# A change to a kernel

A Trainium2 kernel in Tile. Each change is traced through the code before it is run; then its result is given, and at the end why.

## The inputs

From the reference program:

~~~python
D_MODEL = 1024
BATCH = 1
SEQ = 512
DEPTH = 2
GRID_W = 64
CTX_LEN = 256
N_MIXERS = 2
NORM_EPS = 1e-6
ATTN_HEADS = 16
ATTN_KV_HEADS = 4
HEAD_DIM = D_MODEL // ATTN_HEADS
ATTN_GROUP = ATTN_HEADS // ATTN_KV_HEADS
Q_WIDTH = ATTN_HEADS * HEAD_DIM
KV_WIDTH = ATTN_KV_HEADS * HEAD_DIM
QKV_WIDTH = Q_WIDTH + 2 * KV_WIDTH
AXIS_DIM = HEAD_DIM // 2
ROPE_THETA = 10000.0
Q_BLOCK = 128
HGRN_WIDTH = D_MODEL
HGRN_EXPAND = 128
HGRN_HEADS = HGRN_WIDTH // HGRN_EXPAND
HGRN_DK = HGRN_EXPAND
HGRN_DV = HGRN_WIDTH // HGRN_HEADS
HGRN_CHUNK = 64
FFN_HIDDEN = ((8 * D_MODEL // 3 + 255) // 256) * 256
N_ATTN_LAYERS = (DEPTH + 1) // 2
N_HGRN_LAYERS = DEPTH // 2
kernel_name = 'hybrid_gqa_hgrn2_adaln_prefix_dit'
_drawn_inputs = setup_inputs
def setup_inputs(seed: int = 0) -> dict:
    key = jax.random.key(seed)
    ks = jax.random.split(key, 19)
    D = D_MODEL
    def nrm(k, shape, scale):
        return jax.random.normal(k, shape, jnp.float32) * scale
    return {
        'x': nrm(ks[0], (BATCH, SEQ, D), 1.0),
        'c': nrm(ks[1], (BATCH, D), 1.0),
        'ctx': nrm(ks[2], (BATCH, CTX_LEN, D), 1.0),
        'c_ctx': nrm(ks[3], (D,), 1.0),
        'ada_w': nrm(ks[4], (DEPTH, D, 6 * D), 0.5 * D ** -0.5),
        'ada_b': nrm(ks[5], (DEPTH, 6 * D), 0.02),
        'norm_mix_w': 1.0 + nrm(ks[6], (DEPTH, D), 0.05),
        'norm_ffn_w': 1.0 + nrm(ks[7], (DEPTH, D), 0.05),
        'attn_w_qkv': nrm(ks[8], (N_ATTN_LAYERS, D, QKV_WIDTH), D ** -0.5),
        'attn_q_norm': 1.0 + nrm(ks[9], (N_ATTN_LAYERS, HEAD_DIM), 0.05),
        'attn_k_norm': 1.0 + nrm(ks[10], (N_ATTN_LAYERS, HEAD_DIM), 0.05),
        'attn_w_o': nrm(ks[11], (N_ATTN_LAYERS, Q_WIDTH, D), Q_WIDTH ** -0.5),
        'hgrn_w_in': nrm(ks[12], (N_HGRN_LAYERS, D, 5 * HGRN_WIDTH), D ** -0.5),
        'hgrn_lb_logits': nrm(ks[13], (DEPTH, HGRN_WIDTH), 0.5),
        'hgrn_out_norm': 1.0 + nrm(ks[14], (N_HGRN_LAYERS, HGRN_WIDTH), 0.05),
        'hgrn_w_o': nrm(ks[15], (N_HGRN_LAYERS, HGRN_WIDTH, D), HGRN_WIDTH ** -0.5),
        'ffn_w_in': nrm(ks[16], (DEPTH, D, 2 * FFN_HIDDEN), D ** -0.5),
        'ffn_w_out': nrm(ks[17], (DEPTH, FFN_HIDDEN, D), FFN_HIDDEN ** -0.5),
        'final_norm_w': 1.0 + nrm(ks[18], (D,), 0.05),
    }
def setup_inputs(seed=0):
    import zlib
    import numpy as np
    out = dict(_drawn_inputs(seed))
    spreads = {}
    factors = {'ctx': 3.822,
     'norm_mix_w': 3.68,
     'attn_q_norm': 8.0,
     'attn_k_norm': 8.0,
     'hgrn_out_norm': 7.002,
     'norm_ffn_w': 3.188}
    for name, (base, spread) in spreads.items():
        noise = np.random.default_rng([zlib.crc32(name.encode()), seed]).standard_normal(out[name].shape)
        drawn = base * np.exp(spread * noise) if base else spread * noise
        out[name] = __import__('jax').numpy.asarray(drawn.astype(out[name].dtype))
    for name, factor in factors.items():
        out[name] = (out[name] * factor).astype(out[name].dtype)
    return out
~~~

## The kernel

This version passes the check below. Parts that the changes do not touch are left out, as marked.

~~~python
from contextlib import ExitStack
import concourse.bass as bass
import concourse.tile as tile
from concourse import mybir
from concourse.masks import make_identity
from concourse._compat import with_exitstack
F32 = mybir.dt.float32
F32R = mybir.dt.float32r
U8 = mybir.dt.uint8
AF = mybir.ActivationFunctionType
ALU = mybir.AluOpType
AX = mybir.AxisListType
PSUM = bass.MemoryType.PSUM
DRAM = bass.MemoryType.DRAM
P = 128
D = 1024
KT = D // P
NL = 512
NC = 256
T = NL + NC
NT = T // P
NLT = NL // P
EPS = 1e-6
HEADS = 16
KVH = 4
HD = 64
HID = 2816
HT = HID // P
GH = 8
PARTS = [(0, 8), (8, 7), (15, 7)]
HSTEP = 2
LEVELS = [1, 2, 4, 8, 16, 32, 64]
# ... lines 33 to 43 left out
):
    nc = tc.nc
    PE, DVE, ACT, POOL = nc.tensor, nc.vector, nc.scalar, nc.gpsimd
    dma = nc.sync.dma_start
    def dump(name, src):
        if dbg is not None and name in dbg:
            dma(dbg[name], src)
    def pool(name, es=None, **kw):
        return (es or ctx).enter_context(tc.tile_pool(name=name, bufs=1, reuse_waits="tile", **kw))
    cst = pool("cst")
    ring = pool("ring")
    psum = pool("psum", space=PSUM)
    def s2(name):
        return psum.tile([P, 1024], F32, tag="s2", bufs=3, name=name)
    def bank(name):
        return psum.tile([P, 512], F32, tag="b", bufs=2, name=name)
    def split(hi, lo, src, eng=None):
        ACT.copy(hi, src)
        (eng or DVE).tensor_tensor(lo, src, hi.bitcast(F32), op=ALU.subtract)
    def load_split(src, shape, name, eng=None):
# ... lines 64 to 66 left out
        def get(kind, dt, bufs):
            t = ring.tile([P, 1024], dt, tag=kind, bufs=bufs, name=f"{kind}_{name}")
            t = t[:, :n]
            if len(shape) == 3:
                t = t.rearrange("p (a b) -> p a b", a=shape[1])
            return t
        raw, hi, lo = get("raw", F32, 4), get("whi", F32R, 3), get("wlo", F32R, 3)
# ... lines 74 to 76 left out
    def mm3(ps, ahi, alo, bhi, blo, first, last):
        PE.matmul(ps, ahi, bhi, start=first, stop=False)
        PE.matmul(ps, ahi, blo, start=False, stop=False)
        PE.matmul(ps, alo, bhi, start=False, stop=last)
    class Fill:
        def __init__(self):
            self.gens = []
        def add(self, gen):
            self.gens.append(gen)
        def step(self, n=1):
            while n > 0 and self.gens:
                try:
                    next(self.gens[0])
                    n -= 1
                except StopIteration:
                    self.gens.pop(0)
        def drain(self):
            while self.gens:
                self.step(1)
    ident = cst.tile([P, P], F32, name="ident")
    make_identity(nc, ident)
    ones = cst.tile([P, P], F32, name="ones")
    POOL.memset(ones, 1.0)
    epst = cst.tile([P, 1], F32, name="epst")
    POOL.memset(epst, EPS)
    mhalf = cst.tile([P, 1], F32, name="mhalf")
    POOL.memset(mhalf, -0.5)
    sel = cst.tile([4, 2], F32, name="sel")
    POOL.tensor_tensor(sel, ident[0:4, 0:2], ident[0:4, 2:4], op=ALU.add)
    cols2 = cst.tile([P, 48], F32, name="cols2")
    cols1 = cst.tile([P, P], F32, name="cols1")
    c4 = cst.tile([P, KT, 4], F32R, name="c4")
    csil = cst.tile([P, 2, KT], F32, name="csil")
    def nw(which, layer, k):
        i = (0 if which == "mix" else 16) + layer * KT + k
        return cols1[:, i : i + 1]
    def adab(layer, chunk, k):
        return cols1[:, 32 + layer * 48 + chunk * 8 + k :][:, 0:1]
    modc = [cst.tile([P, 6, KT, 2], F32, name=f"modc{l}") for l in range(2)]
    def mcol(layer, chunk, k, v):
        return modc[layer][:, chunk, k, v : v + 1]
    def row_cols(layer, chunk, half, rows):
        pc = bank(f"pc{layer}{chunk}{half}")
        for i in range(4):
            PE.matmul(pc[:, 2 * i : 2 * i + 2], rows[0:4, i * P : (i + 1) * P], sel, start=True, stop=True)
        k0 = half * 4
        bias = cols1[:, 32 + layer * 48 + chunk * 8 + k0 :][:, 0:4]
        DVE.tensor_tensor(
            modc[layer][:, chunk, k0 : k0 + 4, :],
            pc[:, 0:8].rearrange("p (k v) -> p k v", v=2),
            bias.unsqueeze(2).to_broadcast([P, 4, 2]),
            op=ALU.add,
        )
    def ada_reduce(layer, ch, accs):
        for v, a in enumerate(accs):
            pc = bank(f"adc{layer}{ch}{v}")
            for k in range(KT):
                PE.matmul(pc[:, 2 * k : 2 * k + 2], a[:, k * P : (k + 1) * P], ones[:, 0:2],
                          start=True, stop=True)
            DVE.tensor_tensor(
                modc[layer][:, ch, :, v],
                pc[:, 0:16].rearrange("p (k v) -> p k v", v=2)[:, :, 0],
                cols1[:, 32 + layer * 48 + ch * 8 :][:, 0:KT],
                op=ALU.add,
            )
    def ada_acc(layer, ch, accs, load, tmp=None):
        for k in range(KT):
            raw = load(f"adw{layer}{ch}{k}")
            dma(raw, ada_w[layer, k * P : (k + 1) * P, ch * D : (ch + 1) * D])
            for v, a in enumerate(accs):
                cc = csil[:, v, k : k + 1]
                if tmp is None:
                    if k == 0:
                        DVE.tensor_scalar(a, raw, cc, None, op0=ALU.mult)
                    else:
                        DVE.scalar_tensor_tensor(a, raw, cc, a, op0=ALU.mult, op1=ALU.add)
                    yield
                else:
                    for hf in range(2):
                        sl = slice(hf * 512, hf * 512 + 512)
                        if k == 0:
                            POOL.tensor_scalar(a[:, sl], raw[:, sl], cc, 1.0, op0=ALU.mult, op1=ALU.mult)
                        else:
                            t = tmp[:, hf]
                            POOL.tensor_scalar(t, raw[:, sl], cc, 1.0, op0=ALU.mult, op1=ALU.mult)
                            POOL.tensor_tensor(a[:, sl], a[:, sl], t, op=ALU.add)
                        yield
        ada_reduce(layer, ch, accs)
    def ring_raw(name):
        return ring.tile([P, 1024], F32, tag="raw", bufs=4, name=name)
    def sumsq_add(acc, sqp, h, k, first):
        if first:
            ACT.activation(acc, h, AF.Square)
        else:
            sq = sqp.tile([P, T], F32, tag="sq", bufs=2, name=f"sq{k}")
            sq = sq[:, : h.shape[1]]
            ACT.activation(sq, h, AF.Square)
            DVE.tensor_tensor(acc, acc, sq, op=ALU.add)
    def rstd_psum(pl, acc, n):
        nt = n // P
        pc = bank("ssq")
        for t in range(nt):
            PE.matmul(pc[:, 2 * t : 2 * t + 2], acc[:, t * P : (t + 1) * P], ones[:, 0:2], start=True, stop=True)
        rc = pl.tile([P, NT], F32, tag="rc", name="rc")[:, :nt]
        DVE.tensor_scalar(rc, pc[:, 0 : 2 * nt].rearrange("p (t v) -> p t v", v=2)[:, :, 0], 1.0 / D, EPS,
                          op0=ALU.mult, op1=ALU.add)
        POOL.tensor_tensor(rc, rc, mhalf.to_broadcast([P, nt]), op=ALU.pow)
        ps = s2("rstd")
        dg = pl.tile([P, T], F32, tag="KtT", name="dg")
        for t in range(nt):
            sl = slice(t * P, (t + 1) * P)
            DVE.tensor_scalar(dg[:, sl], ident, rc[:, t : t + 1], None, op0=ALU.mult)
            PE.matmul(ps[:, sl], ones, dg[:, sl], start=True, stop=True)
        return ps
    def modulate(es_pool, hs, rst, which, layer, hn_hi, hn_lo, spans):
        a_c = cst.tile([P, KT, 2], F32, name=f"a_{which}{layer}")
# ... lines 193 to 198 left out
        for k in range(KT):
            tmp = es_pool.tile([P, T], F32, tag="sq", bufs=2, name=f"mtmp{k}")
# ... lines 201 to 212 left out
    def hn_tiles(pl):
        hi = [pl.tile([P, T], F32R, name=f"hnh{k}") for k in range(KT)]
        lo = [pl.tile([P, T], F32R, name=f"hnl{k}") for k in range(KT)]
        return hi, lo
# ... lines 217 to 222 left out
    def row_tile(n, parts, name):
        rt = stp.tile([n, P], F32, name=name)
        at = 0
        for src in parts:
            dma(rt[at : at + src.shape[0]], src)
            at += src.shape[0]
        return rt
    rowsc = row_tile(16, [c.rearrange("o (k p) -> (o k) p", p=P), c_ctx.rearrange("(k p) -> k p", p=P)], "rowsc")
    xt = []
    for t in range(NT):
        xx = stp.tile([P, D], F32, tag="xx", bufs=NT, name=f"xx{t}")
# ... lines 234 to 242 left out
    junk = stp.tile([P, D], F32, name="junk")
    rs0 = stp.tile([P, NT], F32, name="rs0")
# ... lines 245 to 249 left out
        DVE.tensor_scalar(xt[t], xt[t], r, None, op0=ALU.mult)
# ... lines 251 to 254 left out
    for k in range(KT):
# ... lines 256 to 258 left out
        h = stp.tile([P, T], F32, name=f"xhT{k}")
# ... lines 260 to 264 left out
    a_c0 = cst.tile([P, KT, 2], F32, name="a_c0")
    kraw = qst.tile([P, NT, 256], F32, tag="kraw", name="kraw")
    accs = [s2(f"kv{i}") for i in range(3)]
# ... lines 268 to 271 left out
        groups.append((len(groups), sum(g_[2] for g_ in groups), n))
    def ada_group(gi, k0, n):
# ... lines 274 to 276 left out
        for kk in range(0, KT, per):
# ... lines 278 to 281 left out
            whi = stp.tile([P, D], F32R, tag="xx", bufs=NT, name=f"adh{gi}{kk}")
            wlo = stp.tile([P, D], F32R, tag="xx", bufs=NT, name=f"adl{gi}{kk}")
            split(whi, wlo, raw, POOL if (kk // per) % 4 == 1 else DVE)
            for j in range(per):
                k = kk + j
                PE.matmul(pa[0:4, 0:wid], c4[:, k, :], whi[:, j * wid : (j + 1) * wid], start=(k == 0), stop=False)
                PE.matmul(pa[0:4, 0:wid], c4[:, k, :], wlo[:, j * wid : (j + 1) * wid],
                          start=False, stop=(k == KT - 1))
        rows = stp.tile([4, 512], F32, tag="arows", bufs=2, name=f"arows{gi}")
        ACT.copy(rows[:, 0:wid], pa[0:4, 0:wid])
        pc = bank(f"pcs{gi}")
        for i in range(2 * n):
            PE.matmul(pc[:, 2 * i : 2 * i + 2], rows[0:4, i * P : (i + 1) * P], sel, start=True, stop=True)
        bias = cols1[:, 32:48].rearrange("p (c k) -> p c k", c=2)[:, :, k0 : k0 + n]
        DVE.tensor_tensor(
# ... lines 297 to 305 left out
    def kv_group(gi, k0, n):
        whi, wlo = load_split(
            attn_w_qkv[0, k0 * P : (k0 + n) * P, 1024:1536].rearrange("(a p) n -> p a n", p=P), [P, n, 512], f"wkv{gi}")
        for j in range(n):
            k = k0 + j
            for v, a, e in SP2:
                DVE.tensor_scalar(xhT[k][:, a:e], xhT[k][:, a:e], a_c0[:, k, v : v + 1], mcol(0, 0, k, v),
                                  op0=ALU.mult, op1=ALU.add)
            split(hn_hi[k], hn_lo[k], xhT[k])
            for t in range(NT):
                ts_ = slice(t * P, (t + 1) * P)
                mm3(acc[t], hn_hi[k][:, ts_], hn_lo[k][:, ts_], whi[:, j], wlo[:, j], k == 0, k == KT - 1)
# ... lines 318 to 322 left out
    rows2 = row_tile(32, [hgrn_lb_logits.rearrange("l (k p) -> (l k) p", p=P),
                          hgrn_out_norm.rearrange("l (k p) -> (l k) p", p=P),
                          final_norm_w.rearrange("(k p) -> k p", p=P)], "rows2")
    pr = bank("pr2")
    PE.transpose(pr[:, 0:32], rows2, ident[0:32, 0:32])
    DVE.tensor_copy(cols2[:, 16:48], pr[:, 0:32])
# ... lines 329 to 331 left out
    def qt_tile(g):
        return keep.tile([P, 4, T], F32R, tag=f"qT{g}", name=f"qT{g}")
    def qt_scratch(g, name):
        t = keep.tile([P, 12, 256], F32, tag=f"qT{g}", name=name)
        t = t.rearrange("p a b -> p (a b)")
        return [t[:, 0:1024], t[:, 1024:2048]], t[:, 2048:3072].rearrange("p (a b) -> p a b", a=2)
    qT = [qt_tile(g) for g in range(KVH)]
    kTh = [keep.tile([P, T], F32R, name=f"kTh{g}") for g in range(KVH)]
    kTl = [keep.tile([P, T], F32R, name=f"kTl{i}") for i in range(KVH // 2)]
    vv = [keep.tile([P, KVH, P], F32R, name=f"vv{t}") for t in range(NT)]
    ropec = qst.tile([P, NLT, HD], F32, name="ropec")
    ropes = qst.tile([P, NLT, HD], F32, name="ropes")
# ... lines 344 to 346 left out
    for nm, wsrc, sc in (("k", attn_k_norm, 1.0), ("q", attn_q_norm, HD ** -0.5)):
        w = qst.tile([P, HD], F32, name=f"w{nm}")
# ... lines 349 to 351 left out
        cw = qst.tile([P, NLT, HD], F32, name=f"cw{nm}")
        sw = qst.tile([P, NLT, HD], F32, name=f"sw{nm}")
# ... lines 354 to 364 left out
    def qk_norm_rope(src, tp, nm):
        w, cw, sw = tabs[nm]
        def tmp(tag, bufs=1):
            tt = qst.tile([P, 512], F32, tag=tag, bufs=bufs, name=tag)
            return tt.rearrange("p (t h d) -> p t h d", t=2, d=HD)
        sq = tmp("qsq")
        ACT.activation(sq, src, AF.Square)
        sst = qst.tile([P, 3, 8], F32, tag="ss", bufs=2, name="ss")
        ss, sr, sa = sst[:, 0], sst[:, 1], sst[:, 2]
        DVE.tensor_reduce(ss, sq.rearrange("p t h d -> p (t h) d"), op=ALU.add, axis=AX.X)
        DVE.tensor_scalar(ss, ss, 1.0 / HD, EPS, op0=ALU.mult, op1=ALU.add)
        ACT.activation(sr, ss, AF.Sqrt)
        DVE.reciprocal(sr, sr)
        DVE.tensor_tensor(sa, sr, sr, op=ALU.mult)
        DVE.tensor_tensor(sa, sa, ss, op=ALU.mult)
        DVE.tensor_scalar(sa, sa, -0.5, 1.5, op0=ALU.mult, op1=ALU.add)
        DVE.tensor_tensor(ss, sr, sa, op=ALU.mult)
        qh = tmp("qhat")
        DVE.tensor_tensor(qh, src, ss.rearrange("p (t h) -> p t h", t=2).unsqueeze(3).to_broadcast([P, 2, 4, HD]),
# ... lines 384 to 401 left out
        DVE.tensor_tensor(r, r, sn, op=ALU.add)
        return r
    for t in range(NT):
        vsrc = acc[t][:, 256:512].rearrange("p (g d) -> p g d", d=HD)
        ACT.copy(kraw[:, t], acc[t][:, 0:256])
        split(vv[t][:, :, 0:HD], vv[t][:, :, HD:P], vsrc)
    def k_pair(tp):
        r = qk_norm_rope(kraw[:, 2 * tp : 2 * tp + 2].rearrange("p t (h d) -> p t h d", d=HD), tp, "k")
        kd = qst.tile([P, 2, KVH, 2, HD], F32R, tag="sp", bufs=2, name="kd")
        kl = qst.tile([P, 2, KVH, HD], F32R, tag="spl", name="kl")
        for i in range(2):
            DVE.tensor_copy(kd[:, :, :, i].rearrange("p t h d -> p (t h) d"), r.rearrange("p t h d -> p (t h) d"))
        POOL.tensor_tensor(kl, r, kd[:, :, :, 0].bitcast(F32), op=ALU.subtract)
        for g in range(KVH):
            pt = bank("ptk")
            for tt in range(2):
                PE.transpose(pt[:, tt * P : (tt + 1) * P], kd[:, tt, g].rearrange("p a d -> p (a d)").bitcast(F32), ident)
            ACT.copy(kTh[g][:, tp * 256 : tp * 256 + 256], pt[:, 0:256])
        for i in range(2):
            pt = bank("ptk")
            for tt in range(2):
                PE.transpose(pt[:, tt * P : (tt + 1) * P],
                             kl[:, tt, 2 * i : 2 * i + 2].rearrange("p a d -> p (a d)").bitcast(F32), ident)
            ACT.copy(kTl[i][:, tp * 256 : tp * 256 + 256], pt[:, 0:256])
    def q_finish(g, tp, ps):
        r = qk_norm_rope(ps.rearrange("p (t h d) -> p t h d", t=2, d=HD), tp, "q")
        qd = qst.tile([P, 2, 4, 2, HD], F32R, tag="sp", bufs=2, name="qd")
        DVE.tensor_copy(qd[:, :, :, g % 2], r)
        POOL.tensor_tensor(qd[:, :, :, 1 - g % 2], r, qd[:, :, :, g % 2].bitcast(F32), op=ALU.subtract)
        for tt in range(2):
            pt = bank("ptq")
            for j in range(4):
                PE.transpose(pt[:, j * P : (j + 1) * P], qd[:, tt, j].rearrange("p a d -> p (a d)").bitcast(F32), ident)
            t = tp * 2 + tt
            ACT.copy(qT[g][:, :, t * P : (t + 1) * P], pt.rearrange("p (h t) -> p h t", h=4))
    def ada_pe(layer, ch):
        pss = s2(f"ada{layer}{ch}")
        for k in range(KT):
            whi, wlo = load_split(ada_w[layer, k * P : (k + 1) * P, ch * D : (ch + 1) * D], [P, D],
                                  f"ada{layer}{ch}{k}", POOL)
            for hf in range(2):
                ps = pss[0:4, hf * 512 : (hf + 1) * 512]
                PE.matmul(ps, c4[:, k, :], whi[:, hf * 512 : (hf + 1) * 512], start=(k == 0), stop=False)
                PE.matmul(ps, c4[:, k, :], wlo[:, hf * 512 : (hf + 1) * 512], start=False, stop=(k == KT - 1))
            yield
        for hf in range(2):
            rows = qst.tile([4, 512], F32, tag="qsq", name=f"arw{layer}{ch}{hf}")
            ACT.copy(rows, pss[0:4, hf * 512 : (hf + 1) * 512])
            row_cols(layer, ch, hf, rows)
            yield
    fill = Fill()
    fill.add(ada_pe(0, 2))
    pend = None
    for g in range(KVH):
        ws = []
        for i in range(2):
            src = attn_w_qkv[0, 512 * i : 512 * (i + 1), g * 256 : (g + 1) * 256].rearrange("(k p) n -> p k n", p=P)
            ws.append(load_split(src, [P, 4, 256], f"wq{g}{i}"))
        for tp in range(3):
            psf = s2(f"q{g}{tp}")
# ... lines 462 to 467 left out
            if g == 0:
                k_pair(tp)
            if pend is not None:
                q_finish(*pend)
            pend = (g, tp, psf[:, 0:512])
            fill.step(1)
    q_finish(*pend)
    fill.drain()
    for g in range(KVH):
        dump(f"kTh{g}", kTh[g].bitcast(F32))
        dump(f"qT{g}", qT[g].bitcast(F32))
    qes.close()
    hpool = pool("hT", side="right")
    hT = [hpool.tile([P, T], F32, name=f"hT{k}") for k in range(KT)]
    def residual_in():
        for k in range(KT):
            ksl = slice(k * P, (k + 1) * P)
            dma(hT[k][:, 0:NL].rearrange("p (t d) -> p t d", d=P), x[0].rearrange("(t p) d -> p t d", p=P)[:, :, ksl])
            dma(hT[k][:, NL:T].rearrange("p (t d) -> p t d", d=P),
                ctx_in[0].rearrange("(t p) d -> p t d", p=P)[:, :, ksl])
        for k in range(KT):
            ps = s2(f"rx{k}")
            for t in range(NT):
                PE.transpose(ps[:, t * P : (t + 1) * P], hT[k][:, t * P : (t + 1) * P], ident)
            ACT.copy(hT[k], ps[:, 0:T])
            yield
    acc_n = hpool.tile([P, T], F32, name="acc_n")
    def residual(o, pl, pc, layer, ch, only_lat=False):
        DVE.scalar_tensor_tensor(hT[o][:, 0:NL], pl, mcol(layer, ch, o, 0), hT[o][:, 0:NL],
                                 op0=ALU.mult, op1=ALU.add)
        if not only_lat:
            DVE.scalar_tensor_tensor(hT[o][:, NL:T], pc, mcol(layer, ch, o, 1), hT[o][:, NL:T],
                                     op0=ALU.mult, op1=ALU.add)
    ap_ = pool("att", att)
    def key_tiles(t):
        return range(4, 6) if t >= NLT else range(NT)
    def scores(h, t):
        g, j = h // 4, h % 4
# ... lines 506 to 510 left out
        for a in range(0, nk, 512):
            e = min(nk, a + 512)
            PE.matmul(ps[:, a:e], q, kTh[g][:, k0 + a : k0 + e], start=True, stop=False)
            PE.matmul(ps[:, a:e], q[hrow], kTl[g // 2][hrow, k0 + a : k0 + e], start=False, stop=True)
        st3 = ap_.tile([P, 4], F32, tag="st3", bufs=4, name="st3")
        DVE.tensor_reduce(st3[:, 0:1], ps[:, :nk], op=ALU.max, axis=AX.X, negate=True)
        pf = ap_.tile([P, T], F32, tag="pf", bufs=3, name="pf")[:, :nk]
        ACT.activation(pf, ps[:, :nk], AF.Exp, bias=st3[:, 0:1], accum_out=st3[:, 1:2])
# ... lines 519 to 521 left out
    def probs_t(h, t, pf, pth, ptl):
        keys = key_tiles(t)
        nk = len(keys) * P
        pt = s2("pt")
        for i in range(len(keys)):
            PE.transpose(pt[:, i * P : (i + 1) * P], pf[:, i * P : (i + 1) * P], ident)
        pv = pt[:, :nk].rearrange("p (k q) -> p k q", q=P)
        qs = slice((t % 2) * P, (t % 2) * P + P)
        split(pth[:, : len(keys), qs], ptl[:, : len(keys), qs], pv)
    def pv_prod(h, qg, pth, ptl, ofp):
        g = h // 4
        rows = slice((h % 2) * HD, (h % 2) * HD + HD)
        other = slice(HD - (h % 2) * HD, P - (h % 2) * HD)
        keys = key_tiles(qg * 2)
        po = bank("po")
        for i, kt in enumerate(keys):
            PE.matmul(po[:, 0:256], vv[kt][:, g, :], pth[:, i, :], start=(i == 0), stop=False)
            PE.matmul(po[:, 0:256], vv[kt][:, g, :], ptl[:, i, :], start=False, stop=(i == len(keys) - 1))
        oc = ofp[rows, qg * 256 : (qg + 1) * 256]
        ACT.copy(oc, po[other, 0:256])
        DVE.tensor_tensor(oc, po[rows, 0:256], oc, op=ALU.add)
    def wo_gen(g, oh, ol):
        wo = [load_split(attn_w_o[0, k * P : (k + 1) * P, :], [P, D], f"wo{k}") for k in (2 * g, 2 * g + 1)]
        for o in range(KT):
            osl = slice(o * P, (o + 1) * P)
            for v, a, e in SP2:
                ps = bank(f"wo{v}")
                for i in range(2):
                    mm3(ps[:, : e - a], wo[i][0][:, osl], wo[i][1][:, osl], oh[i][:, a:e], ol[i][:, a:e],
                        i == 0, i == 1)
                DVE.scalar_tensor_tensor(hT[o][:, a:e], ps[:, : e - a], mcol(0, 2, o, v), hT[o][:, a:e],
                                         op0=ALU.mult, op1=ALU.add)
                yield
            if g == KVH - 1:
                sumsq_add(acc_n, ap_, hT[o], o, o == 0)
    fill, pfill, dfill = Fill(), Fill(), Fill()
    last_norm = [None]
    fill.add(residual_in())
    units = [(h, t) for h in range(HEADS) for t in range(NT)]
    pfs, pts, ofps, ohs = {}, {}, {}, {}
    def second(h, t):
        if t % 2 == 0:
            pts[h, t // 2] = (
                ap_.tile([P, NT, 256], F32R, tag="pth", bufs=2, name="pth"),
                ap_.tile([P, NT, 256], F32R, tag="ptl", bufs=2, name="ptl"),
            )
        probs_t(h, t, pfs.pop((h, t)), *pts[h, t // 2])
    def third(h, t):
        if t % 2 == 0:
            return
        if h % 2 == 0 and t == 1:
            ofps[h // 2] = ap_.tile([P, T], F32, tag="sq", bufs=2, name="ofp")
        pv_prod(h, t // 2, *pts.pop((h, t // 2)), ofps[h // 2])
        if h % 2 == 1 and t == NT - 1:
            a = ap_.tile([P, T], F32R, tag="oh", bufs=3, name="oh")
            b = ap_.tile([P, T], F32R, tag="ol", bufs=3, name="ol")
            split(a, b, ofps.pop(h // 2))
            ohs[h // 2] = (a, b)
            if h % 4 == 3:
                g = h // 4
                prs = [ohs.pop(2 * g), ohs.pop(2 * g + 1)]
                fill.add(wo_gen(g, [p_[0] for p_ in prs], [p_[1] for p_ in prs]))
                if g < 2:
                    accs, tmp = qt_scratch(g, f"acc_{g}")
                    if g == 0:
                        pfill.add(ada_acc(0, 4, accs, ring_raw, tmp))
                    else:
                        dfill.add(ada_acc(0, 3, accs, ring_raw))
    for i in range(len(units) + 3):
        if i < len(units):
# ... lines 592 to 594 left out
        if i >= 3:
            third(*units[i - 3])
        fill.step(1)
        if i < len(units) and pfill.gens:
            with tc.issue_after(last_norm[0].ins):
                pfill.step(1)
        if i % 3 == 0:
            dfill.step(1)
    pfill.drain()
    dfill.drain()
    fill.drain()
    for k in range(KT):
        dump(f"h1_{k}", hT[k])
    att.close()
    def ffn(layer, only_lat, begin, fin):
        n = NL if only_lat else T
        spans = SP2[:1] if only_lat else SP2
        W = n + 2
        if only_lat:
            msp = [(0, 0, 256), (512, 256, 514)]
        else:
            msp = [(0, 0, 512), (512, 512, 770)]
        cols = [(0, 0, NL, 0), (1, NL, T, 2)][: len(spans)]
        es = ExitStack()
        fp = pool(f"ffn{layer}", es)
        hi = [fp.tile([P, W], F32R, name=f"fnh{k}") for k in range(KT)]
        lo = [fp.tile([P, W], F32R, name=f"fnl{k}") for k in range(KT)]
        a_c = cst.tile([P, KT, 2], F32, name=f"a_ffn{layer}")
# ... lines 623 to 627 left out
            sh = modc[layer][:, 3, k]
            DVE.tensor_copy(hi[k][:, NL : NL + 2], sh)
            DVE.tensor_tensor(lo[k][:, NL : NL + 2], sh, hi[k][:, NL : NL + 2].bitcast(F32), op=ALU.subtract)
        for k in range(KT):
            for v, a, e, off in cols:
                ac = a_c[:, k, v : v + 1]
                ACT.activation(hi[k][:, a + off : e + off], hT[k][:, a:e], AF.Copy, scale=ac)
                DVE.scalar_tensor_tensor(lo[k][:, a + off : e + off], hT[k][:, a:e], ac,
                                         hi[k][:, a + off : e + off].bitcast(F32), op0=ALU.mult, op1=ALU.subtract)
        psr = rstd_psum(fp, acc_n, n)
        rst = fp.tile([P, W], F32, name="rst")
        POOL.memset(rst[:, NL : NL + 2], 1.0)
        for v, a, e, off in cols:
            ACT.copy(rst[:, a + off : e + off], psr[:, a:e])
        if begin is not None:
            begin(fp)
        def scaled(ps, tag):
            t = fp.tile([P, T + 2], F32, tag=tag, bufs=2, name=tag)[:, :W]
            if only_lat:
                DVE.tensor_tensor(t[:, 0:256], ps[:, 0:256], rst[:, 0:256], op=ALU.mult)
                DVE.tensor_tensor(t[:, 256:514], ps[:, 512:770], rst[:, 256:514], op=ALU.mult)
            else:
                DVE.tensor_tensor(t, ps[:, 0:W], rst, op=ALU.mult)
            return t
        for part, (j0, nj) in enumerate(PARTS):
            gh = [fp.tile([P, n], F32R, tag=f"gh{i}", name=f"gh{part}_{i}") for i in range(nj)]
            gl = [fp.tile([P, n], F32R, tag=f"gl{i}", name=f"gl{part}_{i}") for i in range(nj)]
            for jj in range(nj):
                pss = []
                for half in range(2):
                    c0 = half * HID + (j0 + jj) * P
                    src = ffn_w_in[layer, :, c0 : c0 + P].rearrange("(k p) n -> p k n", p=P)
                    whi, wlo = load_split(src, [P, KT, P], f"fi{layer}_{j0 + jj}_{half}")
                    ps = s2("ffi")
                    for k in range(KT):
                        for o_, a, e in msp:
                            mm3(ps[:, o_ : o_ + e - a], whi[:, k], wlo[:, k], hi[k][:, a:e], lo[k][:, a:e],
                                k == 0, k == KT - 1)
                    pss.append(ps)
                ta = scaled(pss[0], "ta")
                for v, a, e, off in cols:
                    ACT.activation(ta[:, a + off : e + off], ta[:, a + off : e + off], AF.Silu,
                                   bias=ta[:, NL + v : NL + v + 1])
                tu = scaled(pss[1], "tu")
                for v, a, e, off in cols:
                    DVE.scalar_tensor_tensor(tu[:, a + off : e + off], tu[:, a + off : e + off],
                                             tu[:, NL + v : NL + v + 1], ta[:, a + off : e + off],
                                             op0=ALU.add, op1=ALU.mult)
                for v, a, e, off in cols:
                    split(gh[jj][:, a:e], gl[jj][:, a:e], tu[:, a + off : e + off])
            for o in range(KT):
                src = ffn_w_out[layer, j0 * P : (j0 + nj) * P, o * P : (o + 1) * P].rearrange(
                    "(k p) n -> p k n", p=P)
                whi, wlo = load_split(src, [P, nj, P], f"fo{layer}_{part}_{o}")
                pps = []
                for _, a, e in spans:
                    ps = bank("ffo")
                    for jj in range(nj):
                        mm3(ps[:, : e - a], whi[:, jj], wlo[:, jj], gh[jj][:, a:e], gl[jj][:, a:e],
                            jj == 0, jj == nj - 1)
                    pps.append(ps[:, : e - a])
                residual(o, pps[0], pps[-1], layer, 5, only_lat)
                if part == len(PARTS) - 1:
                    sumsq_add(acc_n[:, :n], fp, hT[o][:, :n], o, o == 0)
            if fin is not None:
                fin(part, fp)
        es.close()
    def ada_ffn(layer, ch, fp):
        nv = 2 if layer == 0 or ch < 2 else 1
        accs = [fp.tile([P, D], F32, tag=f"adacc{v}", name=f"adacc{layer}{ch}{v}") for v in range(nv)]
        f = Fill()
        f.add(ada_acc(layer, ch, accs, lambda n: fp.tile([P, D], F32, tag="adraw", bufs=2, name=n)))
        f.drain()
        if nv == 1:
            POOL.memset(modc[layer][:, ch, :, 1], 0.0)
    def ada_layer1(part, fp):
        for ch in {0: (0, 1, 2), 1: (3, 4, 5), 2: ()}[part]:
            ada_ffn(1, ch, fp)
    ffn(0, False, lambda fp: ada_ffn(0, 5, fp), ada_layer1)
    for k in range(KT):
        dump(f"h2_{k}", hT[k])
    if dbg is not None and dbg.get("stop") == 2:
        return
    hg = ExitStack()
    hp = pool("hgrn", hg)
    hi, lo = hn_tiles(hp)
    rst = rstd_psum(hp, acc_n, T)
    modulate(hp, hT, rst, "mix", 1, hi, lo, SP2)
    masks = hp.tile([P, 7, P], U8, name="masks")
    mraw = hp.tile([P, 7, P], F32, tag="S", name="mraw")
# ... lines 718 to 720 left out
    lbt = hp.tile([P, 6, GH], F32, name="lbt")
# ... lines 722 to 732 left out
    DVE.tensor_scalar(oml, lb, -1.0, 1.0, op0=ALU.mult, op1=ALU.add)
    DVE.tensor_scalar(noml, oml, -1.0, None, op0=ALU.mult)
    def w_in(c0, n, k0, nk, name):
        src = hgrn_w_in[0, k0 * P : (k0 + nk) * P, c0 : c0 + n].rearrange("(k p) n -> p k n", p=P)
        return load_split(src, [P, nk, n], name)
    def token_proj(c0, ntok, name, evac):
        ws = [w_in(c0, 256, 4 * i, 4, f"{name}{i}") for i in range(2)]
        for t in range(ntok):
            ps = s2(name)
            ts_ = slice(t * P, (t + 1) * P)
            for k in range(KT):
                wh, wl = ws[k // 4]
                mm3(ps[:, 0:256], hi[k][:, ts_], lo[k][:, ts_], wh[:, k % 4], wl[:, k % 4], k == 0, k == KT - 1)
            evac(t, ps[:, 0:256])
            yield
    def trans_proj(c0, ps, spans, name):
        wh, wl = w_in(c0, P, 0, KT, name)
        for _, a, e in spans:
            for k in range(KT):
                mm3(ps[:, a:e], wh[:, k], wl[:, k], hi[k][:, a:e], lo[k][:, a:e], k == 0, k == KT - 1)
                if k % 4 == 3 and not (k == KT - 1 and e == spans[-1][2]):
                    yield
    def lvl(ap, b):
        return ap.rearrange("p (a h b) -> p a h b", h=2, b=b)
    hv = {}
    def pair_proj(pr_):
        v2 = hp.tile([P, NT, 256], F32, tag="v2", bufs=2, name="v2")
        sg2 = hp.tile([P, NLT, 256], F32, tag="sg2", bufs=1, name="sg2")
        hv["v", pr_], hv["g", pr_] = v2, sg2
        yield from token_proj(4 * D + pr_ * 256, NT, f"hv{pr_}", lambda t, ps: ACT.copy(v2[:, t], ps))
    def gate_proj(pr_):
        sg2 = hv["g", pr_]
        yield from token_proj(D + pr_ * 256, NLT, f"hg{pr_}",
                              lambda t, ps: ACT.activation(sg2[:, t], ps, AF.Sigmoid))
    def head_proj(h):
        qps = s2("hq")
        yield from trans_proj(h * P, qps, SP2[:1], f"hq{h}")
        q = hp.tile([P, NL], F32, tag="q", bufs=2, name="q")
        ACT.copy(q, qps[:, 0:NL])
        yield
        FB = hp.tile([P, 2, T], F32, tag="FB", name="FB")
        KD = hp.tile([P, 2, T], F32, tag="KD", bufs=2, name="KD")
        QD = hp.tile([P, 2, NL], F32, tag="QD", bufs=2, name="QD")
        hv["x", h] = (q, FB, KD, QD)
        for d in range(2):
            zps = s2("hz")
            yield from trans_proj((2 + d) * D + h * P, zps, SP2, f"hz{h}{d}")
            sg = hp.tile([P, T], F32, tag="sq", bufs=2, name="sgz")
            ACT.activation(sg, zps[:, :T], AF.Sigmoid)
            POOL.tensor_scalar(FB[:, d], sg, oml[:, h : h + 1], lb[:, h : h + 1], op0=ALU.mult, op1=ALU.add)
            POOL.tensor_scalar(KD[:, d], sg, noml[:, h : h + 1], oml[:, h : h + 1], op0=ALU.mult, op1=ALU.add)
            DVE.tensor_tensor(QD[:, d], q, FB[:, d, 0:NL], op=ALU.mult)
            yield
    def scan_head(h):
        q, FB, KD, QD = hv.pop(("x", h))
        v2, sg2 = hv["v", h // 2], hv["g", h // 2]
        dsl = slice((h % 2) * P, (h % 2) * P + P)
        kfb = hp.tile([P, NL], F32, tag="kfb", name="kfb")
        DVE.tensor_tensor(kfb, KD[:, 0, 0:NL], KD[:, 1, 0:NL], op=ALU.add)
        A = hp.tile([P, NL], F32, tag="A", bufs=2, name="A")
        ps = bank("lv")
        for ck in range(NLT):
            cs = slice(ck * P, (ck + 1) * P)
            PE.matmul(ps[:, cs], kfb[:, cs], q[:, cs], start=True, stop=True)
        ACT.copy(A, ps)
        yield
        tot = FB
        QDf = QD.rearrange("p d t -> p (d t)")
        for li, b in enumerate(LEVELS):
            kc = hp.tile([P, NL], F32, tag="kc", bufs=2, name="kc")
            for half in range(2):
                ACT.copy(lvl(kc, b)[:, :, half], lvl(KD[:, half, 0:NL], b)[:, :, half])
            ps = bank("lv")
            for ck in range(NLT):
                cs = slice(ck * P, (ck + 1) * P)
                base = NL + ck * P
                one = QDf[:, base : base + 1]
                dims = [[2 * b, P // (2 * b)], [b - NL, 2]]
                if b > 1:
                    dims.append([1, b])
                mv = bass.AP(tensor=one.tensor, offset=one.offset, ap=[list(one.ap[0])] + dims)
                PE.matmul(ps[:, cs], kc[:, cs], mv, start=True, stop=True)
            t2 = tot.rearrange("p d (a h) -> p d a h", h=2)
            def scale(eng, dst, half, d, src_half):
                n = dst.shape[1] // (2 * b)
                view = lvl(dst, b)[:, :, half]
                f = t2[:, d, 0:n, src_half].unsqueeze(2).to_broadcast([P, n, b])
                eng.tensor_tensor(view, view, f, op=ALU.mult)
# ... lines 821 to 824 left out
            nt = hp.tile([P, 2, T // (2 * b)], F32, tag=f"tot{2 * b}", name=f"tot{2 * b}")
# ... lines 826 to 830 left out
            )
            tot = nt
            yield
        order = {0: [4, 5, 0, 1, 2], 1: [5, 4, 3, 2, 1]}
        S = hp.tile([P, 2, NLT, P], F32, tag="S", name="S")
        KtT = hp.tile([P, 10, P], F32, tag="KtT", name="KtT")
        seq = [(d, ck) for d in range(2) for ck in order[d]]
        for i0 in range(0, 10, 4):
            part = seq[i0 : i0 + 4]
            pt = bank("ktp")
            for i, (d, ck) in enumerate(part):
                PE.transpose(pt[:, i * P : (i + 1) * P], KD[:, d, ck * P : (ck + 1) * P], ident)
            ACT.copy(KtT[:, i0 : i0 + len(part)], pt[:, : len(part) * P].rearrange("p (c t) -> p c t", t=P))
        yield
        for d in range(2):
            pu = bank("pu")
            lat = [0, 1, 2, 3] if d == 0 else [3, 2, 1, 0]
            prev = None
            for i, ck in enumerate(order[d]):
                if i == 4:
                    pu = bank("pu")
                pus = pu[:, (i % 4) * P : (i % 4 + 1) * P]
                PE.matmul(pus, KtT[:, d * 5 + i], v2[:, ck, dsl], start=True, stop=True)
                if i == 0:
                    prev = hp.tile([P, P], F32, tag="s0", bufs=2, name="s0")
                    ACT.copy(prev, pus)
                else:
                    dst = S[:, d, lat[i - 1]]
                    DVE.scalar_tensor_tensor(dst, prev, tot[:, d, ck : ck + 1], pus, op0=ALU.mult, op1=ALU.add)
                    prev = dst
            yield
        po = bank("ho")
        for ck in range(NLT):
            cs = slice(ck * P, (ck + 1) * P)
            PE.matmul(po[:, cs], A[:, cs], v2[:, ck, dsl], start=True, stop=False)
            PE.matmul(po[:, cs], QD[:, 0, cs], S[:, 0, ck], start=False, stop=False)
            PE.matmul(po[:, cs], QD[:, 1, cs], S[:, 1, ck], start=False, stop=True)
        sq = hp.tile([P, NL], F32, tag="kfb", name="osq")
        ACT.activation(sq, po, AF.Square)
        ss = hp.tile([P, NLT], F32, tag="oss", bufs=2, name="oss")
# ... lines 871 to 873 left out
        on = hp.tile([P, NLT, P], F32, tag="on", name="on")
        DVE.tensor_tensor(on, po.rearrange("p (c d) -> p c d", d=P),
                          ss.unsqueeze(2).to_broadcast([P, NLT, P]), op=ALU.mult)
        POOL.tensor_tensor(on, on, sg2[:, :, dsl], op=ALU.mult)
        yield
        pt = bank("hot")
        for ck in range(NLT):
            PE.transpose(pt[:, ck * P : (ck + 1) * P], on[:, ck], ident)
        wcol = cols2[:, 32 + h : 33 + h]
        oth = hp.tile([P, NL], F32R, tag=f"oth{h % 2}", name="oth")
        otl = hp.tile([P, NL], F32R, tag=f"otl{h % 2}", name="otl")
        ACT.activation(oth, pt, AF.Copy, scale=wcol)
        DVE.scalar_tensor_tensor(otl, pt, wcol, oth.bitcast(F32), op0=ALU.mult, op1=ALU.subtract)
        hv["o", h] = (oth, otl)
    def wo_pair(pr_):
        wo = [load_split(hgrn_w_o[0, k * P : (k + 1) * P, :], [P, D], f"hwo{k}") for k in (2 * pr_, 2 * pr_ + 1)]
        os_ = [hv.pop(("o", 2 * pr_ + i)) for i in range(2)]
        for o in range(KT):
            osl = slice(o * P, (o + 1) * P)
            ps = s2("hwo")[:, 0:NL]
            for i in range(2):
                mm3(ps, wo[i][0][:, osl], wo[i][1][:, osl], os_[i][0], os_[i][1], i == 0, i == 1)
            residual(o, ps, None, 1, 2, True)
            if pr_ == GH // 2 - 1:
                sumsq_add(acc_n[:, :NL], hp, hT[o][:, :NL], o, o == 0)
            yield
    fill = Fill()
    fill.add(pair_proj(0))
    fill.add(head_proj(0))
    fill.drain()
    for h in range(GH):
        if h % 2 == 0:
            fill.add(gate_proj(h // 2))
        if h + 1 < GH:
            if h % 2 == 1:
                fill.add(pair_proj(h // 2 + 1))
            fill.add(head_proj(h + 1))
        if h % 2 == 0 and h >= 2 and h < GH - 2:
            fill.add(wo_pair(h // 2 - 1))
        if h == GH - 1:
            fill.add(wo_pair(h // 2 - 1))
        for _ in scan_head(h):
            fill.step(HSTEP)
        if h + 1 < GH:
            fill.drain()
    fill.add(wo_pair(GH // 2 - 1))
    fill.drain()
    for k in range(KT):
        dump(f"h3_{k}", hT[k])
    hg.close()
    ffn(1, True, None, None)
    fe = ExitStack()
    fp = pool("fin", fe)
    rst = rstd_psum(fp, acc_n, NL)
    ob = [fp.tile([P, D], F32, name=f"ob{t}") for t in range(NLT)]
    for k in range(KT):
        y = fp.tile([P, NL], F32, tag="fy", bufs=2, name="fy")
        DVE.scalar_tensor_tensor(y, hT[k][:, 0:NL], cols2[:, 40 + k : 41 + k], rst[:, 0:NL],
                                 op0=ALU.mult, op1=ALU.mult)
        pt = bank("fin")
        for t in range(NLT):
            PE.transpose(pt[:, t * P : (t + 1) * P], y[:, t * P : (t + 1) * P], ident)
        for t in range(NLT):
            ACT.copy(ob[t][:, k * P : (k + 1) * P], pt[:, t * P : (t + 1) * P])
    for t in range(NLT):
        dma(out[0, t * P : (t + 1) * P, :], ob[t])
    fe.close()
_INS = ['x', 'c', 'ctx', 'c_ctx', 'ada_w', 'ada_b', 'norm_mix_w', 'norm_ffn_w', 'attn_w_qkv',
        'attn_q_norm', 'attn_k_norm', 'attn_w_o', 'hgrn_w_in', 'hgrn_lb_logits', 'hgrn_out_norm',
        'hgrn_w_o', 'ffn_w_in', 'ffn_w_out', 'final_norm_w']
_OUTS = [((1, 512, 1024), 'float32')]
def _tables():
# ... lines 946 to 948 left out
    inv = (f(10000.0) ** (-(np.arange(16, dtype=f) * f(2.0) / f(32)))).astype(f)
    ar = (pos // 64).astype(f)[:, None] * inv
    ac = (pos % 64).astype(f)[:, None] * inv
    cr, sr, cc, sc = np.cos(ar), np.sin(ar), np.cos(ac), np.sin(ac)
    cos = np.concatenate([cr, cr, cc, cc], axis=1).astype(f)
    sin = np.concatenate([-sr, sr, -sc, sc], axis=1).astype(f)
    s = np.arange(P)[:, None]
    t = np.arange(P)[None, :]
    ms = [((s // (2 * b) == t // (2 * b)) & ((s // b) % 2 != (t // b) % 2)) for b in LEVELS]
    masks = np.stack(ms, axis=1).astype(f)
    return {"rope_cos": cos, "rope_sin": sin, "scan_masks": np.ascontiguousarray(masks)}
def kernel(**inputs):
    import numpy as _np
    import concourse.bacc as _bacc
    import concourse.tile as _tile
    from concourse import mybir as _mybir
    from concourse.bass_utils import run_bass_kernel_spmd as _run
    nc = _bacc.Bacc("TRN2", target_bir_lowering=False, num_devices=1)
    arrays, args = {}, []
    every = [(n, _np.ascontiguousarray(inputs[n])) for n in _INS] + list(_tables().items())
    for name, a in every:
        arrays[f"in_{name}_dram"] = a
        args.append(nc.dram_tensor(f"in_{name}_dram", a.shape, _mybir.dt.from_np(a.dtype), kind="ExternalInput").ap())
    for i, (shape, dtype) in enumerate(_OUTS):
        dt = _mybir.dt.from_np(_np.dtype(dtype))
        args.append(nc.dram_tensor(f"out_{i}_dram", shape, dt, kind="ExternalOutput").ap())
# ... lines 975 to 980 left out
~~~

## The check

Each version is built for the chip and then run in the instruction-level simulator with its race detector on. The run must end, and the outputs must be finite and agree with the reference within bounds. A version can fail by a data race, a semaphore race, a deadlock, NaN or inf, wrong values, a read of memory that it has not written, or a refusal by the build. The simulator fills memory that was never written with NaN and refuses most reads of bytes that still belong to an earlier tile. Tile gives a tile its slot at its first write; tiles of one tag take their slots in the order in which the code first writes them, while other ready work may be reordered; a deadlock over slots is found when the kernel is built.

## Change 1, to the kernel above

~~~diff
--- before.py
+++ after.py
@@ -552,8 +552,6 @@
                 DVE.scalar_tensor_tensor(hT[o][:, a:e], ps[:, : e - a], mcol(0, 2, o, v), hT[o][:, a:e],
                                          op0=ALU.mult, op1=ALU.add)
                 yield
-            if g == KVH - 1:
-                sumsq_add(acc_n, ap_, hT[o], o, o == 0)
     fill, pfill, dfill = Fill(), Fill(), Fill()
     last_norm = [None]
     fill.add(residual_in())
@@ -606,7 +604,7 @@
     for k in range(KT):
         dump(f"h1_{k}", hT[k])
     att.close()
-    def ffn(layer, only_lat, begin, fin):
+    def ffn(layer, only_lat, begin, late):
         n = NL if only_lat else T
         spans = SP2[:1] if only_lat else SP2
         W = n + 2
@@ -634,13 +632,16 @@
                 ACT.activation(hi[k][:, a + off : e + off], hT[k][:, a:e], AF.Copy, scale=ac)
                 DVE.scalar_tensor_tensor(lo[k][:, a + off : e + off], hT[k][:, a:e], ac,
                                          hi[k][:, a + off : e + off].bitcast(F32), op0=ALU.mult, op1=ALU.subtract)
-        psr = rstd_psum(fp, acc_n, n)
         rst = fp.tile([P, W], F32, name="rst")
         POOL.memset(rst[:, NL : NL + 2], 1.0)
-        for v, a, e, off in cols:
-            ACT.copy(rst[:, a + off : e + off], psr[:, a:e])
-        if begin is not None:
-            begin(fp)
+        def token_scale():
+            for k in range(KT):
+                sumsq_add(acc_n[:, :n], fp, hT[k][:, :n], k, k == 0)
+            psr = rstd_psum(fp, acc_n, n)
+            for v, a, e, off in cols:
+                ACT.copy(rst[:, a + off : e + off], psr[:, a:e])
+        fill = Fill()
+        begin(fill, fp)
         def scaled(ps, tag):
             t = fp.tile([P, T + 2], F32, tag=tag, bufs=2, name=tag)[:, :W]
             if only_lat:
@@ -664,6 +665,8 @@
                             mm3(ps[:, o_ : o_ + e - a], whi[:, k], wlo[:, k], hi[k][:, a:e], lo[k][:, a:e],
                                 k == 0, k == KT - 1)
                     pss.append(ps)
+                if part == 0 and jj == 0:
+                    token_scale()
                 ta = scaled(pss[0], "ta")
                 for v, a, e, off in cols:
                     ACT.activation(ta[:, a + off : e + off], ta[:, a + off : e + off], AF.Silu,
@@ -675,6 +678,7 @@
                                              op0=ALU.add, op1=ALU.mult)
                 for v, a, e, off in cols:
                     split(gh[jj][:, a:e], gl[jj][:, a:e], tu[:, a + off : e + off])
+                fill.step(2)
             for o in range(KT):
                 src = ffn_w_out[layer, j0 * P : (j0 + nj) * P, o * P : (o + 1) * P].rearrange(
                     "(k p) n -> p k n", p=P)
@@ -686,24 +690,25 @@
                         mm3(ps[:, : e - a], whi[:, jj], wlo[:, jj], gh[jj][:, a:e], gl[jj][:, a:e],
                             jj == 0, jj == nj - 1)
                     pps.append(ps[:, : e - a])
+                if part == 0 and o == 0:
+                    late(fill, fp)
+                fill.step(2)
                 residual(o, pps[0], pps[-1], layer, 5, only_lat)
                 if part == len(PARTS) - 1:
                     sumsq_add(acc_n[:, :n], fp, hT[o][:, :n], o, o == 0)
-            if fin is not None:
-                fin(part, fp)
+        fill.drain()
         es.close()
     def ada_ffn(layer, ch, fp):
         nv = 2 if layer == 0 or ch < 2 else 1
         accs = [fp.tile([P, D], F32, tag=f"adacc{v}", name=f"adacc{layer}{ch}{v}") for v in range(nv)]
-        f = Fill()
-        f.add(ada_acc(layer, ch, accs, lambda n: fp.tile([P, D], F32, tag="adraw", bufs=2, name=n)))
-        f.drain()
+        yield from ada_acc(layer, ch, accs, lambda n: fp.tile([P, D], F32, tag="adraw", bufs=2, name=n))
         if nv == 1:
             POOL.memset(modc[layer][:, ch, :, 1], 0.0)
-    def ada_layer1(part, fp):
-        for ch in {0: (0, 1, 2), 1: (3, 4, 5), 2: ()}[part]:
-            ada_ffn(1, ch, fp)
-    ffn(0, False, lambda fp: ada_ffn(0, 5, fp), ada_layer1)
+    def ada_last(fill, fp):
+        fill.drain()
+        for ch in range(6):
+            fill.add(ada_ffn(1, ch, fp))
+    ffn(0, False, lambda fill, fp: fill.add(ada_ffn(0, 5, fp)), ada_last)
     for k in range(KT):
         dump(f"h2_{k}", hT[k])
     if dbg is not None and dbg.get("stop") == 2:
@@ -843,21 +848,19 @@
             ACT.copy(KtT[:, i0 : i0 + len(part)], pt[:, : len(part) * P].rearrange("p (c t) -> p c t", t=P))
         yield
         for d in range(2):
-            pu = bank("pu")
             lat = [0, 1, 2, 3] if d == 0 else [3, 2, 1, 0]
-            prev = None
+            pus = []
             for i, ck in enumerate(order[d]):
-                if i == 4:
+                if i % 4 == 0:
                     pu = bank("pu")
-                pus = pu[:, (i % 4) * P : (i % 4 + 1) * P]
-                PE.matmul(pus, KtT[:, d * 5 + i], v2[:, ck, dsl], start=True, stop=True)
-                if i == 0:
-                    prev = hp.tile([P, P], F32, tag="s0", bufs=2, name="s0")
-                    ACT.copy(prev, pus)
-                else:
-                    dst = S[:, d, lat[i - 1]]
-                    DVE.scalar_tensor_tensor(dst, prev, tot[:, d, ck : ck + 1], pus, op0=ALU.mult, op1=ALU.add)
-                    prev = dst
+                pus.append(pu[:, (i % 4) * P : (i % 4 + 1) * P])
+                PE.matmul(pus[i], KtT[:, d * 5 + i], v2[:, ck, dsl], start=True, stop=True)
+            prev = hp.tile([P, P], F32, tag="s0", bufs=2, name="s0")
+            ACT.copy(prev, pus[0])
+            for i, ck in enumerate(order[d][1:], 1):
+                dst = S[:, d, lat[i - 1]]
+                DVE.scalar_tensor_tensor(dst, prev, tot[:, d, ck : ck + 1], pus[i], op0=ALU.mult, op1=ALU.add)
+                prev = dst
             yield
         po = bank("ho")
         for ck in range(NLT):
@@ -894,34 +897,46 @@
             for i in range(2):
                 mm3(ps, wo[i][0][:, osl], wo[i][1][:, osl], os_[i][0], os_[i][1], i == 0, i == 1)
             residual(o, ps, None, 1, 2, True)
-            if pr_ == GH // 2 - 1:
-                sumsq_add(acc_n[:, :NL], hp, hT[o][:, :NL], o, o == 0)
             yield
     fill = Fill()
     fill.add(pair_proj(0))
     fill.add(head_proj(0))
     fill.drain()
-    for h in range(GH):
+    for h in range(GH - 2):
         if h % 2 == 0:
             fill.add(gate_proj(h // 2))
-        if h + 1 < GH:
-            if h % 2 == 1:
-                fill.add(pair_proj(h // 2 + 1))
-            fill.add(head_proj(h + 1))
-        if h % 2 == 0 and h >= 2 and h < GH - 2:
-            fill.add(wo_pair(h // 2 - 1))
-        if h == GH - 1:
+        if h % 2 == 1:
+            fill.add(pair_proj(h // 2 + 1))
+        fill.add(head_proj(h + 1))
+        if h % 2 == 0 and h >= 2:
             fill.add(wo_pair(h // 2 - 1))
         for _ in scan_head(h):
             fill.step(HSTEP)
-        if h + 1 < GH:
-            fill.drain()
+        fill.drain()
+    sa, sb = scan_head(GH - 2), scan_head(GH - 1)
+    fill.add(gate_proj(GH // 2 - 1))
+    fill.add(head_proj(GH - 1))
+    for _ in range(2):
+        next(sa)
+        fill.step(4)
+    fill.drain()
+    fill.add(wo_pair(GH // 2 - 2))
+    next(sa)
+    live = [sb, sa]
+    while live:
+        for g_ in list(live):
+            try:
+                next(g_)
+            except StopIteration:
+                live.remove(g_)
+        fill.step(1)
+    fill.drain()
     fill.add(wo_pair(GH // 2 - 1))
     fill.drain()
     for k in range(KT):
         dump(f"h3_{k}", hT[k])
     hg.close()
-    ffn(1, True, None, None)
+    ffn(1, True, lambda fill, fp: None, lambda fill, fp: None)
     fe = ExitStack()
     fp = pool("fin", fe)
     rst = rstd_psum(fp, acc_n, NL)
~~~

### Trace

1. Hunks in diff order.
 - `wo_gen` loses `sumsq_add(acc_n, ap_, ...)`: touches `acc_n` and tag `sq` of pool `att`.
 - The `ffn` signature replaces `fin` with `late`.
 - `token_scale()` now computes `acc_n` from `hT`, then `rstd_psum` and `rst`. It is called at `part == 0 and jj == 0` and uses tags `sq`, `KtT`, `rc`, one `b` bank and one `s2` tile.
 - `begin(fill, fp)` only queues work. `fill.step(2)` follows each `jj`.
 - In the `o` loop, `late(fill, fp)` at part 0, o 0, then `fill.step(2)`, both between the `ffo` matmuls and `residual`. `fill.drain()` comes before `es.close()`.
 - `ada_ffn` becomes a generator. `ada_last` drains and queues six layer-1 chunks.
 - The `scan_head` `pu` loop issues five matmuls first, then the state chain: tags `b`, `s0`, `S`.
 - `wo_pair` loses its `sumsq_add`.
 - The head loop stops at `GH - 2`. Heads 6 and 7 are interleaved as `sa`, `sb`.

2. Is `acc_n` written before it is read? `token_scale` runs `sumsq_add(acc_n[:, :n], fp, hT[k][:, :n], k, k == 0)` for k=0..7. k=0 writes by `ACT.activation(acc, h, AF.Square)`, and k=1..7 add through `sq`. `rstd_psum(fp, acc_n, n)` follows. No part-0 `residual` has yet been emitted, so `hT` still holds the block input. The closing `sumsq_add` under `part == len(PARTS) - 1` still feeds the next `rstd_psum(hp, acc_n, T)` and the final norm. Both removed sums are covered by this call.

3. Are there enough `s2` slots at `token_scale`? `pss` holds two `ffi` tiles whose readers are the `scaled` calls, which need `rst`. `rstd_psum` takes `s2("rstd")` as the third tile, and `s2` has `bufs=3`. It needs neither `ffi` tile released: its inputs are `acc_n`, `ones`, `mhalf` and `ident`. `ACT.copy(rst...)` then frees it and `scaled` proceeds. The `ssq` bank at that point competes with no open `ffo`. The count is exactly three, so it fits.

4. Which bytes of `rst` are read? `POOL.memset(rst[:, NL : NL + 2], 1.0)` writes 512:514, and the copies write 0:512 and, for layer 0, 514:770. `scaled` reads 0:770, or 0:514 for layer 1. All are written ahead of the first `scaled(pss[0], "ta")`.

5. When is layer 0's gate chunk 5 finished? `begin` queues `ada_ffn(0, 5, fp)`. There `nv = 2` and `tmp is None`, so `ada_acc` yields once per (k, v): 8 × 2 = 16 yields. `ada_reduce(layer, ch, accs)` stands after the loop, so only the 17th `next` runs it. Part 0 is `(0, 8)`: jj=0 advances yields 1–2, jj=3 yields 7–8, jj=7 yields 15–16. After sixteen steps the generator is suspended at its last yield, with `ada_reduce` not emitted.

6. What is emitted next? At o=0 of part 0:
 - `load_split(...)` for `fo0_0_0`.
 - `for _, a, e in spans: ps = bank("ffo")` twice, since layer 0 works on both spans (latent and context; `residual` takes `pps[0]` and `pps[-1]` separately, 512 and 256 columns). Both are written by `mm3`.
 - `late(fill, fp)`, i.e. `ada_last`, whose first line is `fill.drain()`. The 17th `next` runs `ada_reduce`: `pc = bank("adc050")`, matmuls, and a DVE add into `modc[0][:, 5, :, 0]`; then the same with `adc051`.
 - Only then `residual(o, pps[0], pps[-1], layer, 5, only_lat)`.

7. How many `b` slots are there? `psum.tile([P, 512], F32, tag="b", bufs=2, name=name)` gives two. The PSUM page of the Trainium skill gives 8 banks of 2 KiB per partition: three `s2` tiles of 4 KiB take six and the two `b` tiles take the other two. There is no spare bank.

8. Can `adc050` get a slot? Both slots belong to the `ffo` tiles at o=0, which were first written earlier in the code under the same tag. The only readers of those tiles are the two `DVE.scalar_tensor_tensor` in `residual`, so the slots return only after them. Those instructions take `mcol(layer, ch, o, 0)` and `mcol(layer, ch, o, 1)`, that is `modc[0][:, 5, 0, 0:2]`. These bytes are written by `ada_reduce`'s two adds, emitted before `residual`, so `residual` waits on them. Those adds read `pc`, the bank `adc050` and then `adc051`. The chain is: `adc050` matmul → a free `b` slot → `residual` on `ffo` → `modc` chunk 5 → DVE add on `adc050`. It closes on itself.

9. Could reordering break the cycle? Within tag `b`, first writes keep code order: ffo, ffo, adc050. Other work can move, but every edge in step 8 is either a data dependence or the slot order of that tag. The latent half alone does not escape: freeing the first `ffo` tile needs `mcol(0, 5, 0, 0)`, which needs `adc050` itself. Earlier `b` tiles do not help either, because two slots hold at most the two `ffo` tiles once both are written. The removed arrangement ran `begin(fp)`, drained, before any `ffo` existed. The cycle stands on every schedule.

10. Would the later `fill.step(2)` calls meet the same thing? Layer-1 reductions emitted between `ffo` and `residual` write `modc[1]`, which `residual` of layer 0 does not read, so the `ffo` tiles can be freed first. Those cases do not form this cycle.

11. Interleaved heads: `sa` is three yields ahead, so in round r `sb` reaches yield r and `sa` yield r+3.
 - `FB` of head 7 is written after `sa`'s level 0, its last reader of head 6's `FB`.
 - `tot128` has one slot. `sb` writes it in round 8, while `sa`'s d=1 reads of the old one come later in that round. Those reads depend on nothing from `sb`'s new `tot128`, so ready work can pass the blocked write.
 - `KtT`: `sb` writes in round 9, `sa` last reads in round 8. `S`: `sb` in round 10, `sa`'s last read in round 9.
 - `oth0` of head 6 is written in round 10, and `wo_pair(2)` has emitted all eight `o` by round 8.
 The scale and mask lines of the level loop are left out, so nothing is claimed of them.

12. The new `pu` loop holds two banks per direction, i=0..3 and i=4. Its stt readers need `prev`, `tot` and `pus[i]`, none of which takes a further bank. It fits two slots.

13. The certain fault is step 8, a slot cycle that holds whatever the order of other work. It should surface as the build schedules the first output block of `ffn(0)`, before any value is computed. The heads' interleaving is only a secondary risk. The expectation is a deadlock found at build.

Verdict before the run: it deadlocks (chance of passing: 4 in 100).

### Result

The version deadlocked.

~~~text
DeadlockException: Deadlock detected!
Tile adacc100_6539 (needed by I-6543, InstTensorScalarPtr from kernel.py::150) is waiting for a slot of tag 'adacc0' of pool 'ffn0' (bufs=1); all of that tag's slots are held by adacc050_5575.
Tile adacc101_6540 (needed by I-6544, InstTensorScalarPtr from kernel.py::150) is waiting for a slot of tag 'adacc1' of pool 'ffn0' (bufs=1); all of that tag's slots are held by adacc051_5576.
Tile adw102_6665 (needed by I-6666, InstDMACopy from kernel.py::145) is waiting for a slot of tag 'adraw' of pool 'ffn0' (bufs=2); all of that tag's slots are held by adw100_6541, adw101_6603.
Tile adc050_6519 (needed by I-6520, InstMatmult from kernel.py::134) is waiting for a slot of tag 'b' of pool 'psum' (bufs=2); all of that tag's slots are held by ffo_6469, ffo_6494.
Tile whi_fo0_0_4_6734 (needed by I-6737, InstTensorCopy from kernel.py::61) is waiting for a slot of tag 'whi' of pool 'ring' (bufs=3); all of that tag's slots are held by whi_fo0_0_1_6548, whi_fo0_0_2_6610, whi_fo0_0_3_6672.
Tile raw_fi0_8_0_6995 (needed by I-6998, InstDMACopy from kernel.py::74) is waiting for a slot of tag 'raw' of pool 'ring' (bufs=4); all of that tag's slots are held by raw_fo0_0_4_6733, raw_fo0_0_5_6795, raw_fo0_0_6_6857, raw_fo0_0_7_6919.
If the tiles on a line above must be live at the same time, raise bufs= for their tag or give some of them another tag.
  line 990, in kernel: with _tile.TileContext(nc) as tc:
~~~

## Trying a fix

Step 8 found this cycle: adc050_6519 waits for tag b (bufs=2), held by ffo_6469 and ffo_6494. The adacc0, adacc1 and adraw lines are its chunk successors, whi and raw its followers. Draining chunk 5 before the first ffo write supplies the missing order.

~~~diff
--- before.py
+++ after.py
@@ -680,4 +680,6 @@
                     split(gh[jj][:, a:e], gl[jj][:, a:e], tu[:, a + off : e + off])
                 fill.step(2)
+            if part == 0:
+                late(fill, fp)
             for o in range(KT):
                 src = ffn_w_out[layer, j0 * P : (j0 + nj) * P, o * P : (o + 1) * P].rearrange(
@@ -691,6 +693,4 @@
                             jj == 0, jj == nj - 1)
                     pps.append(ps[:, : e - a])
-                if part == 0 and o == 0:
-                    late(fill, fp)
                 fill.step(2)
                 residual(o, pps[0], pps[-1], layer, 5, only_lat)
~~~

The drain emits adc050 and adc051 while no ffo tile exists, so modc[0] chunk 5 is complete before residual. Layer-1 reductions still fall between ffo and residual, but residual reads only modc[0] and can free both banks. The 64 yields of the six chunks fit the remaining 76 steps. No tile is added. The main risk is a second fault, hidden so far, in the interleaved heads 6 and 7, whose level lines are partly left out. Chance of passing: 85 in 100.

The patched version passed the check.

The run confirms the cycle's cause, and the patch cures the fault for the check (the patched version was not run on a chip). All six deferred chunks stay queued. It gives up only the placement of chunk 5's reduction between output block 0's matmuls and `residual`. Another place is inside the `o` loop, ahead of `bank("ffo")`, under the old condition. The pass of heads 6 and 7 rests partly on lines left out.

## Why change 1 failed

The rule is slot order within a tag, given under "The check": a tile first written later in the code waits while earlier tiles of its tag hold all the slots, so at least one of those tiles must be able to finish its reads without the waiting tile's result. Here both `ffo` tiles needed it. Before the change, `begin(fp)` ran chunk 5 through a local `Fill` and drained it, so its reduction stood ahead of the first `bank("ffo")` in the code.

On a chip. The build stops while the instructions are being ordered, so no program exists and nothing reaches a chip.

The trace in hindsight. Step 8 holds, on step 5's yield count and step 7's two slots. Step 10 was exercised by the patched version, which keeps `fill.step(2)` ahead of `residual`. By the yield counts, layer 1's reductions of chunks 1 and 2 fall there at o=1 and o=5 of part 1, and that of chunk 5 at o=2 of part 2, and the build found no deadlock. Step 11's interleaving and the slot counts of steps 3 and 12 are unchanged in the patched version, so the pass agrees with them; the level loop of step 11 rests partly on left-out lines.

To carry over. When deferred work is drained between a tile's producer and its consumer, check whether that work needs a slot of a tag whose slots are all held until the consumer has run, and also produces, directly or through other work, something that the consumer needs. Count the generator's yields, since code after the last yield needs one more `next`.
